# A change to a kernel

A Trainium2 kernel in raw Bass. Each change is traced through the code before it is run; then its result is given, and at the end why.

## The inputs

From the reference program:

~~~python
D_MODEL = 1024
BATCH = 1
SEQ = 256
DEPTH = 2
N_A_LAYERS = DEPTH // 2
N_B_LAYERS = DEPTH - N_A_LAYERS
D_FF = 2816
CHUNK = 128
GMLP_HALF = 2 * D_MODEL
GMLP_GROUPS = 16
GMLP_GROUP_DIM = GMLP_HALF // GMLP_GROUPS
N_HEADS = 8
QK_NOPE = 128
QK_ROPE = 64
V_DIM = 128
KV_RANK = 256
Q_RANK = 512
Q_BLOCK = 128
ROPE_THETA = 10000.0
RMS_EPS = 1e-6
LN_EPS = 1e-5
NEG_INF = -1e30
DEPTH_2 = 1
RET_HEADS = 4
RET_DK = 64
RET_DV = 128
RET_QK = RET_HEADS * RET_DK
RET_V = RET_HEADS * RET_DV
FOX_HEADS = 8
FOX_DH = 64
FOX_W = FOX_HEADS * FOX_DH
D_FF_2 = -(-8 * D_MODEL // (3 * 256)) * 256
ROPE_BASE = 10000.0
EPS = 1e-6
IN_SIZES = (RET_QK, RET_QK, RET_V, RET_V, FOX_W, FOX_W, FOX_W, FOX_HEADS, D_MODEL, D_MODEL)
IN_COLS = sum(IN_SIZES)
_drawn_inputs = setup_inputs
def setup_inputs(seed=0):
    out = dict(first_inputs(seed))
    for name, value in second_inputs(seed + 1).items():
        if name != "x":
            out[name + "_2"] = value
    return out
def setup_inputs(seed=0):
    import zlib
    import numpy as np
    out = dict(_drawn_inputs(seed))
    spreads = {}
    factors = {'ffn_post_g': 3.545,
     'mix_pre_g': 2.775,
     'gmlp_ln_g': 6.568,
     'gmlp_ln_b': 6.641,
     'gmlp_b_s': 4.179,
     'kv_norm_g': 4.416,
     'kv_a_norm_g': 4.601,
     'mla_q_norm_g': 8.0,
     'g_mix_2': 6.411,
     'g_ret_norm_2': 8.0,
     'g_fox_q_2': 8.0,
     'g_fox_k_2': 8.0,
     'g_ffn_2': 7.154}
    for name, (base, spread) in spreads.items():
        noise = np.random.default_rng([zlib.crc32(name.encode()), seed]).standard_normal(out[name].shape)
        drawn = base * np.exp(spread * noise) if base else spread * noise
        out[name] = __import__('jax').numpy.asarray(drawn.astype(out[name].dtype))
    for name, factor in factors.items():
        out[name] = (out[name] * factor).astype(out[name].dtype)
    return out
~~~

## The kernel

This version passes the check below. Parts that the changes do not touch are left out, as marked.

~~~python
from contextlib import ExitStack
import math
import numpy as np
import concourse.bass as bass
from concourse import mybir
ALU = mybir.AluOpType
ACT = mybir.ActivationFunctionType
AX_X = mybir.AxisListType.X
F32 = mybir.dt.float32
F32R = mybir.dt.float32r
I32 = mybir.dt.int32
P = 128
BANK = 512
SLOTS = 6
UNIT = 1024
RMS_EPS = 1e-6
LN_EPS = 1e-5
ROPE_BASE = 10000.0
# ... lines 19 to 22 left out
def shape_constants(s, rope, heads_r):
# ... lines 24 to 37 left out
    freq = (1.0 / (ROPE_BASE ** (np.arange(half, dtype=f) / f(half))).astype(f)).astype(f)
    ang = (np.arange(s, dtype=f)[:, None] * freq[None, :]).astype(f).astype(np.float64)
# ... lines 40 to 47 left out
def gate_up_tiles(gate, up, width):
    def tiled(w):
        stages, d, f = w.shape
        return w.reshape(stages, d // (2 * P), 2, P, f // width, width).transpose(0, 4, 1, 3, 2, 5)
    both = np.stack([tiled(gate), tiled(up)], axis=5)
    return np.ascontiguousarray(both.reshape(both.shape[:4] + (4 * width,)))
def laid_out(arrays):
    out = dict(arrays)
# ... lines 56 to 63 stand in the diff
    S, D = a["x"].shape[1:]
    TT = S // P
    KC = D // P
    F = a["ffn_w_down"].shape[2]
    NF = a["ffn_tiles"].shape[1]
    FT = F // NF
    HALF = a["gmlp_ln_g"].shape[-1]
    GROUPS = a["gmlp_w_s"].shape[1]
    GD = HALF // GROUPS
    R_KV = a["w_ukv"].shape[0]
    R_Q = a["mla_w_uq"].shape[1]
    ROPE = a["w_dkv"].shape[1] - R_KV
# ... lines 76 to 88 left out
    with ctx:
        def sb(name, shape, dt=F32):
            return ctx.enter_context(nc.sbuf_tensor(name, shape, dt))
        sems = {}
        def sem(name):
            if name not in sems:
                sems[name] = ctx.enter_context(nc.semaphore(name))
            return sems[name]
        raw = sb("raw", [P, SLOTS, UNIT])
        whi = sb("whi", [P, SLOTS, UNIT], F32R)
        wlo = sb("wlo", [P, SLOTS, UNIT], F32R)
# ... lines 100 to 109 left out
        gcol = sb("gcol", [P, P])
# ... lines 111 to 116 left out
        ps = ctx.enter_context(nc.psum_tensor("ps", [P, 8, BANK], F32))
        def view(at, *dims):
            n = math.prod(dims)
            v = arena[:, at:at + n]
            names = "abcd"[:len(dims)]
            if len(dims) == 1:
                return v
# ... lines 124 to 134 stand in the diff
        krope2 = view(640, TT, 2, ROPE)
        krt2 = view(12800, 2, S)
        knt = view(1152, H, S)
        v_mla = view(3200, TT, H * P)
        qlat = view(5248, TT, R_Q)
        qnt = view(6272, H, S)
        qrope = view(8320, TT, H, ROPE)
        qrt = view(9344, H // 2, S)
        rope_t = view(10368, 2, H * RH)
# ... lines 144 to 191 left out
        def root(name, scale, eps, n=1, signals=1, halves=1):
# ... lines 193 to 195 left out
        def pre(k, t):
# ... lines 197 to 226 left out
        raw_in = [sem(f"raw_in{i}") for i in range(SLOTS)]
# ... lines 228 to 251 left out
        def _(sp):
            use = [0] * SLOTS
            def take(s):
                use[s] += 1
                return use[s] - 1
            def load(s, n, dst, src):
                if not (isinstance(n, int) and n == 0):
                    sp.wait_ge(lo_done[s], n)
                sp.dma_start(dst, src).then_inc(raw_in[s], 16)
            def pair(s):
                return raw[:, s, :].rearrange("p (c n) -> p c n", c=2)
            def gate_up(s, n, tiles, j):
                load(s, n, raw[:, s, :], tiles[bass.ds(j, 1), s, :, :].rearrange("a p n -> p (a n)"))
            def rows(s, n, w, c):
                wc = w[:, bass.ds(c, 1), :].rearrange("p c n -> p (c n)")
                load(s, n, raw[:, s, :], wc)
            def chunked(w):
                return w.rearrange("(c p) n -> p c n", p=P)
            def ffn_first(tiles, slots=range(4)):
                for s in slots:
                    gate_up(s, take(s), tiles, 0)
            ffns = [0]
# ... lines 274 to 280 stand in the diff
                    for s in range(4):
                        gate_up(s, take(s), tiles, 1)
                ahead, behind = [n - 1 for n in use[:4]], [n - 1 for n in use[4:]]
                parts = len(between) + 1
                for part in range(parts):
                    with sp.Fori(1 + part * (NF - 2) // parts, 1 + (part + 1) * (NF - 2) // parts) as j:
                        for s in range(4):
                            gate_up(s, j + ahead[s], tiles, j + 1)
                        for f in range(2):
                            rows(4 + f, j + behind[f], down, j * 2 + f)
                    if part < len(between):
                        between[part]()
                for s in range(SLOTS):
                    use[s] += NF - 2
                xraw = extra(ffns[0])
                ffns[0] += 1
                for f in range(2):
                    sp.dma_start(xraw[:, f, :], down[:, 2 * NF - 2 + f, :]).then_inc(sem(f"end_in{f}"), 16)
                if following:
                    following()
# ... lines 301 to 305 left out
            def wide(w, col0, tiles):
                base = list(use)
                with sp.Fori(0, tiles) as i:
                    for s in range(4):
                        tile512(s, i + base[s], w, i * BANK + col0)
                for s in range(4):
                    use[s] += tiles
            def one_tile(w, col):
                return lambda: [tile512(s, take(s), w, col) for s in range(4)]
            def all_rows(slots, w):
                for c, s in enumerate(slots):
# ... lines 317 to 336 stand in the diff
            def load_post(g):
                k = posts[0]
                if k >= 2:
                    sp.wait_ge(sem("h_new"), 4 * (k - 1))
# ... lines 341 to 349 stand in the diff
                sp.dma_start(sin2[:], a["c_sin"].rearrange("(t p) d -> p t d", p=P)).then_inc(sem("rope2_in"), 16)
                sp.dma_start(bfor[:], a["b_forget_2"][0].partition_broadcast(P)).then_inc(sem("bfor_in"), 16)
            def load_ln(dst, src, half):
                cut = slice(half * HALF // 2, (half + 1) * HALF // 2)
                sp.dma_start(dst[:, cut], src[0, cut].partition_broadcast(P)).then_inc(sem("ln_in"), 16)
            w_in = chunked(a["gmlp_w_in"][0])
            ffn_rest(a["ffn_tiles"][0], a["ffn_w_down"][0, 0],
# ... lines 357 to 372 left out
            ffn(a["ffn_tiles"][1], a["ffn_w_down"][0, 1],
                (lambda: load_post(a["ffn_post_g"][0, 1]), lambda: load_post(a["ffn_post_g"][1, 0])), all_dkv)
            ukv = chunked(a["w_ukv"])
            def ukv_unit(i):
                s = UKV[i]
                w = ukv[:, i % 2, (i // 2) * UNIT:(i // 2 + 1) * UNIT]
                load(s, take(s), raw[:, s, :], w)
            ukv_unit(0)
            ukv_unit(1)
# ... lines 382 to 388 stand in the diff
                load(s, take(s), raw[:, s, 0:768], w)
            all_rows(WO, chunked(a["mla_w_o"][0]))
            w_in2 = chunked(a["w_in_2"][0])
            ffn(a["ffn_tiles"][3], a["ffn_w_down"][1, 1],
                (lambda: load_post(a["ffn_post_g"][1, 1]),), one_tile(w_in2, MIX2[0]))
            s = 4
            load(s, take(s), raw[:, s, 0:8 * KC].rearrange("p (c n) -> p c n", c=KC), w_in2[:, :, Z_F:Z_F + 8])
            def mix2_tiles(first, last):
                for n in range(first, last):
                    one_tile(w_in2, MIX2[n])()
            mix2_tiles(1, 3)
            sp.wait_ge(sem("h_new"), 24)
            sp.dma_start(upto, a["c_upto"]).then_inc(sem("cum_c_in"), 16)
            sp.dma_start(ones, a["c_ones"]).then_inc(sem("cum_c_in"), 16)
# ... lines 403 to 408 left out
            sp.dma_start(decay, a["c_decay"].rearrange("p (h n) -> p h n", h=HR)).then_inc(sem("decay_in"), 16)
            sp.dma_start(gret, a["g_ret_norm_2"][0].partition_broadcast(P)).then_inc(sem("gret_in"), 16)
            def selectors(pad, base):
                for e in range(2):
                    at_ = base[e]
                    sp.dma_start(pad[at_:at_ + 32, e::2, :], a["c_sel"][:, e::2, :]).then_inc(sem("sel_in"), 16)
            selectors(qpad, (64, 0))
            mix2_tiles(4, 7)
            sp.wait_ge(*sums("foxk", 1))
# ... lines 418 to 428 left out
            ffn(a["ffn_tiles"][4], a["w_down_2"][0])
            for n, (t, at, width) in enumerate(ENDS):
                sp.wait_ge(sem("h_new"), 29 + n)
                cut = slice(at, at + width)
                sp.dma_start(out[0, t * P:(t + 1) * P, cut], h[:, t, cut]).then_inc(sem("out_done"), 16)
            sp.wait_ge(sem("out_done"), 16 * len(ENDS))
        @block.gpsimd
        def _(pool):
# ... lines 437 to 443 left out
            step(nc.gpsimd.affine_select(out=ident[:], in_=ident[:], compare_op=ALU.is_ge, fill=0.0, base=0,
                                         pattern=[[-1, P]], channel_multiplier=1))
            nc.gpsimd.affine_select(out=ident[:], in_=ident[:], compare_op=ALU.is_ge, fill=0.0, base=0,
                                    pattern=[[1, P]], channel_multiplier=-1).then_inc(sem("ident_made"), 1)
# ... lines 448 to 455 stand in the diff
                if halves == 2:
                    step(nc.gpsimd.tensor_scalar(total, total, st("s_" + name)[:, 1:2], eps, ALU.add, ALU.add))
                else:
                    step(nc.gpsimd.tensor_scalar(total, total, scale, eps, ALU.mult, ALU.add))
# ... lines 460 to 462 left out
        def _(act):
            use = [0] * SLOTS
            seen = {}
            own = [0]
            def count(name, by=1):
                seen[name] = seen.get(name, 0) + by
                return seen[name]
            def high(s, n, gain=None, width=None, each=None):
                act.wait_ge(raw_in[s], n * 16 + 16)
                if not (isinstance(n, int) and n == 0):
                    act.wait_ge(slot_used[s], n)
                if gain is not None:
                    for c in range(2):
                        cut, k = slice(c * BANK, c * BANK + (width or BANK)), gain_col[gain] + 2 * s + c
                        ins = nc.scalar.activation(whi[:, s, cut], raw[:, s, cut], ACT.Copy, scale=gcol[:, k:k + 1])
                elif each is not None:
                    ins = nc.scalar.activation(whi[:, s, 0:width], raw[:, s, 0:width], ACT.Copy, scale=gcol[:, each:each + 1])
                else:
                    ins = nc.scalar.copy(whi[:, s, 0:width or UNIT], raw[:, s, 0:width or UNIT])
                ins.then_inc(hi_done[s], 1)
            def take(s):
                use[s] += 1
                return use[s] - 1
            def highs(slots, gain=None, width=None):
                for s in slots:
                    high(s, take(s), gain, width)
            def following(gain=None, width=None):
                return lambda s: high(s, take(s), gain, width)
# ... lines 491 to 495 left out
            def ffn_first(name, pre):
                more = following(name)
                act.wait_ge(*rooted(pre + "0"))
                tile0()
                gated_tile(0, pre)
                for s in range(3):
                    more(s)
                act.wait_ge(*rooted(pre + "1"))
# ... lines 504 to 510 stand in the diff
                def first_hidden(j=0):
                    act.wait_ge(sem("hid_full"), b + j + 1)
                    nc.scalar.copy(hthi[:].rearrange("p c n -> p (c n)"), ps[:, 6, :]).then_inc(sem("ht_high"), 1)
                def place_blocks(j):
                    act.wait_ge(sem("hid_blocks"), j + (turned + 1 - early))
                    for i in range(2):
                        for k in range(4):
                            out = hid_turned[32 * k:32 * k + 32, :].rearrange("p (ct i x) -> p i ct x", ct=4, i=4)[:, i]
                            ins = nc.scalar.copy(out, hid_blocks[32 * i:32 * i + 32, k * P:(k + 1) * P].rearrange(
                                "p (ct x) -> p ct x", ct=4))
                    ins.then_inc(sem("hid_turned"), 1)
                def turned_hidden(j):
                    act.wait_ge(sem("hid_direct"), j + (turned + 1 - early))
                    act.wait_ge(sem("hid_turned"), j + (turned + 1 - early))
                    nc.scalar.copy(hthi[:].rearrange("p c n -> p (c n)"), hid_turned).then_inc(sem("ht_high"), 1)
                def turned_tile(t):
# ... lines 527 to 531 left out
                    for f in range(2 * t):
                        act.wait_ge(*latest(4 + f))
                        nc.scalar.copy(hthi[:, f, cut], ps[:, 6 + f, 0:P]).then_inc(sem("ht_high"), 1)
                def tile(j, last=turned_hidden):
                    for s in range(3):
                        high(s, j + base[s], name)
                    act.wait_ge(slot_used[3], j + base[3])
# ... lines 539 to 541 left out
                    if last is turned_hidden:
                        place_blocks(j)
                        act.wait_ge(slot_used[5], j + base[5])
                        turned_hidden(j)
                    for s in (4, 5):
                        high(s, j + base[s])
                    if last is first_hidden:
                        first_hidden(j)
                if early:
                    first_hidden()
# ... lines 552 to 557 stand in the diff
                with act.Fori(2 if amid else 1, NF - 1) as j:
                    tile(j)
                for s in range(SLOTS):
                    use[s] += NF - 2
                n = count("ffns")
                xraw = extra(n - 1)
                for f in range(2):
                    act.wait_ge(sem(f"end_in{f}"), 16 * n)
                    nc.scalar.copy(xhi[:, f, :], xraw[:, f, :]).then_inc(sem("x_high"), 1)
# ... lines 567 to 584 left out
            def squares(src, name, t, part):
                if sum_before[name]:
                    act.wait_ge(sem("sum_ready"), sum_before[name])
                nc.scalar.activation(sq_out[:, 0:src.shape[-1]] if part is None
                                     else sq_out[:, part * BANK:(part + 1) * BANK], src, ACT.Square,
                                     scale=square_scale.get(name, 1.0), accum_out=st("s_" + name)[:, part or 0:(part or 0) + 1]).then_inc(sem("sum_ready"), 1)
# ... lines 591 to 640 left out
            def wide(pairs, gain, root, func, dst, then, opening, between=None):
                base = list(use)
                def tile(i, par, more, first=False):
                    def evacuate(t):
                        return nc.scalar.activation(dst(t, i * 1024 + par * BANK), ps[:, 4 + 2 * par + t, :], func,
                                                    scale=st(f"r_{root}{t}"))
                    if first:
                        act.wait_ge(*rooted(root + "0"))
                        tile0()
                        evacuate(0)
                    for s in range(3):
                        more(s)
                    if first:
                        act.wait_ge(*rooted(root + "1"))
                    act.wait_ge(slot_used[3], i * 2 + (base[3] + par))
                    for t in range(1 if first else 0, TT):
                        ins = evacuate(t)
                    ins.then_inc(sem("wide_read"), 1)
                    more(3)
                def more(i, par):
                    return lambda s: high(s, i * 2 + (base[s] + par), gain)
                tile(0, 0, more(0, 0), opening)
                tile(0, 1, more(0, 1))
                if between:
                    between()
                if pairs > 2:
                    with act.Fori(1, pairs - 1) as i:
                        for par in range(2):
                            tile(i, par, more(i, par))
                tile(pairs - 1, 0, more(pairs - 1, 0))
                for s in range(4):
                    use[s] += 2 * pairs - 1
                tile(pairs - 1, 1, then)
            act.dma_start(gcol[:, 0:row], a["gain_cols"]).then_inc(sem("gcol_in"), 16)
            act.wait_ge(sem("pool_own"), 1)
            nc.scalar.activation(st("table"), half_neg[:, 0:1], ACT.Silu)
# ... lines 677 to 691 stand in the diff
                act.wait_ge(sem(f"x_in{t}"), 16)
# ... lines 693 to 702 stand in the diff
            act.wait_ge(*rooted("pre_ffn001"))
# ... lines 704 to 723 stand in the diff
                               ).then_inc(sem("flip_high"), 1)
                if r < 2:
                    highs([4 + r])
                if r >= 2 and r < 7:
                    highs(W_OUT[2 * r + 2:2 * r + 4])
            done = latest(W_OUT[-1])
            after_rows("post_mix0", "pre_ffn01", done, following("ffn01"))
            ffn_first("ffn01", "pre_ffn01")
            highs([4, 5])
            rest = ffn_rest("ffn01", "pre_ffn01", following("kv", R_KV + ROPE))
# ... lines 734 to 737 left out
            def ckv_out(t):
                act.wait_ge(*rooted(f"pre_kv{t}"))
                nc.scalar.activation(ckv[:, t, :], ps[:, t, 0:R_KV + ROPE], ACT.Copy,
                                     scale=st(f"r_pre_kv{t}")).then_inc(sem("ckv_ready"), 1)
# ... lines 742 to 753 left out
            nc.scalar.copy(kthi[:, 8:10, :].rearrange("p c n -> p (c n)"), ps[:, 6, :]).then_inc(sem("flip_high"), 1)
            act.wait_ge(sem("krt_full"), 1)
            for e in range(2):
                own = slice(64 * e, 64 * e + 64)
                nc.scalar.copy(krt2[own, e, :], ps[own, 7, 0:S]).then_inc(sem("krt_ready"), 1)
# ... lines 759 to 775 left out
            rest = ffn_rest("ffn10", "pre_kv", following("mix1"))
# ... lines 777 to 779 left out
            def q_out(t):
                act.wait_ge(*rooted(f"pre_mix1{t}"))
                nc.scalar.activation(qlat[:, t, :], ps[:, 4 + t, :], ACT.Copy,
                                     scale=st(f"r_pre_mix1{t}")).then_inc(sem("qlat_ready"), 1)
# ... lines 784 to 819 left out
            def exponentials(kind, scale_of, probs, turned_probs, sums_of, after=None):
                for i in range(H + 1):
                    if i < H:
                        act.wait_ge(sem(kind + "_max_ready"), i + 1)
                        for t in range(TT):
                            blk = probs[:, i % 3, 0:P] if t == 0 else probs[:, i % 3, P:3 * P]
                            ins = nc.scalar.activation(blk, blk, ACT.Exp, bias=st(f"{kind}_nmax{i}", TT)[:, t:t + 1],
                                                       scale=scale_of(t), accum_out=sums_of(i, t))
# ... lines 828 to 857 left out
            rest = ffn_rest("ffn11", "pre_ffn11", following("mix2"))
# ... lines 859 to 866 left out
            def mix2_out(n, t, func=ACT.Copy):
                return nc.scalar.activation(z[:, t, MIX2[n]:MIX2[n] + BANK], ps[:, MIX2_BANK[n] + t, :], func,
                                            scale=st(f"r_pre_mix2{t}"))
# ... lines 870 to 884 left out
            for n in range(1, 4):
                for s in range(2):
                    more(s)
                if n == 3:
                    act.wait_ge(sem("f_turned"), 1)
                    for t in range(TT):
                        ins = nc.scalar.activation(st("f16", 32)[:, 16 * t:16 * t + 16], ps[:, 1, 16 * t:16 * t + 16], ACT.Copy,
                                                   scale=st(f"r_pre_mix2{t}"))
                    ins.then_inc(sem("f_ready"), 1)
                more(2)
                if n == 3:
                    act.wait_ge(sem("logf_x"), 1)
                    nc.scalar.activation(logf[:, 1, :], logf[:, 1, :], ACT.Exp, scale=-1.0).then_inc(sem("logf_e"), 1)
# ... lines 898 to 900 left out
                if n == 2:
                    act.wait_ge(*f_done)
                    nc.scalar.copy(f_t, ps[0:16, 0, 0:S]).then_inc(sem("f_read"), 1)
# ... lines 904 to 945 left out
            def fox_probs(i):
                act.wait_ge(sem("fox_pt_full"), i + 1)
                nc.scalar.copy(pt2_sb[:, i % 2, :], ps[:, 6, 0:3 * P]).then_inc(sem("fox_pt_ready"), 1)
# ... lines 949 to 1008 left out
        def _(dve):
# ... lines 1010 to 1015 left out
            def mark(ins):
                own[0] += 1
                ins.then_inc(sem("dve_own"), 1)
            def settle():
                dve.wait_ge(sem("dve_own"), own[0])
            def f32(x):
                return x.bitcast(F32)
            def low(s, n, gain=None, width=None, each=None):
                dve.wait_ge(hi_done[s], n + 1)
                if gain is not None:
                    for c in range(2):
                        cut, k = slice(c * BANK, c * BANK + (width or BANK)), gain_col[gain] + 2 * s + c
                        ins = nc.vector.scalar_tensor_tensor(out=wlo[:, s, cut], in0=raw[:, s, cut], scalar=gcol[:, k:k + 1],
                                                             in1=f32(whi[:, s, cut]), op0=ALU.mult, op1=ALU.subtract)
                elif each is not None:
                    ins = nc.vector.scalar_tensor_tensor(out=wlo[:, s, 0:width], in0=raw[:, s, 0:width],
                                                         scalar=gcol[:, each:each + 1], in1=f32(whi[:, s, 0:width]),
                                                         op0=ALU.mult, op1=ALU.subtract)
                else:
                    w = slice(0, width or UNIT)
                    ins = nc.vector.tensor_tensor(wlo[:, s, w], raw[:, s, w], f32(whi[:, s, w]), ALU.subtract)
                ins.then_inc(lo_done[s], 1)
            def take(s):
                use[s] += 1
                return use[s] - 1
            def lows(slots, gain=None, width=None):
                for s in slots:
                    low(s, take(s), gain, width)
            def following(gain=None, width=None):
                return lambda s: low(s, take(s), gain, width)
# ... lines 1046 to 1063 left out
            def ffn_first(name, pre):
                more = following(name)
                count("tile0_done")
                gated_tile(0, pre, count("silu_done"))
                for s in range(3):
                    more(s)
                gated_tile(1, pre, count("silu_done"))
                more(3)
# ... lines 1072 to 1078 stand in the diff
                    nc.vector.tensor_tensor(htlo[:].rearrange("p c n -> p (c n)"), ps[:, 6, :],
                                            f32(hthi[:]).rearrange("p c n -> p (c n)"), ALU.subtract
                                            ).then_inc(sem("ht_low"), 1)
# ... lines 1082 to 1096 left out
                def tile(j, turned=turned_hidden):
# ... lines 1098 to 1104 left out
                    if turned is turned_hidden:
                        hid_direct()
                        turned_hidden(j)
                    for s in (4, 5):
                        low(s, j + base[s])
                    if turned is first_hidden:
                        first_hidden(j)
                if first_turns[name]:
# ... lines 1113 to 1118 stand in the diff
                with dve.Fori(2 if amid else 1, NF - 1) as j:
                    tile(j)
                for s in range(SLOTS):
# ... lines 1122 to 1152 left out
            def renew(name, t, halves=(0, 1)):
                dve.wait_ge(*rooted(f"{name}{t}"))
                settle()
                for half in halves:
                    cut = slice(half * BANK, (half + 1) * BANK)
                    nc.vector.scalar_tensor_tensor(out=h[:, t, cut], in0=fg[:, t, cut], scalar=st(f"r_{name}{t}"),
                                                   in1=h[:, t, cut], op0=ALU.mult, op1=ALU.add).then_inc(sem("h_new"), 1)
# ... lines 1160 to 1216 left out
            def wide(pairs, gain, then):
                base = list(use)
                with dve.Fori(0, pairs - 1) as i:
                    for par in range(2):
                        for s in range(4):
                            low(s, i * 2 + (base[s] + par), gain)
                for s in range(4):
                    use[s] += 2 * pairs - 2
                for s in range(4):
                    low(s, take(s), gain)
                for s in range(4):
                    then(s)
# ... lines 1229 to 1249 left out
            k = gain_col["ffn00"]
            for s in range(4):
                for c, done in enumerate((sem("chunk_low"), lo_done[s])):
                    dve.wait_ge(sem("xt_high"), 2 * s + c + 1)
                    nc.vector.tensor_tensor(ktlo[:, 2 * s + c, :], xt[:, 2 * s + c, :], f32(kthi[:, 2 * s + c, :]), ALU.subtract
                                            ).then_inc(sem("xt_low"), 1)
                    if c:
                        dve.wait_ge(hi_done[s], take(s) + 1)
# ... lines 1258 to 1264 stand in the diff
            count("tile0_done")
            for s in range(3):
                more(s)
# ... lines 1268 to 1280 stand in the diff
                mark(nc.vector.tensor_scalar(whole, whole, ROUND, -ROUND, ALU.add, ALU.add))
                settle()
                src = ang
                for part in TWO_PI:
                    for t in range(TT):
                        mark(nc.vector.scalar_tensor_tensor(out=dst[:, t, :], in0=whole[:, t, :], scalar=-part,
                                                            in1=src[:, t, :], op0=ALU.mult, op1=ALU.add))
                    settle()
                    src = dst
# ... lines 1290 to 1297 stand in the diff
            V_TILES = HALF // BANK
            for k in range(2 * V_TILES):
                if k + 1 < 2 * V_TILES:
                    lows([0, 1, 2, 3], "mix0")
                else:
                    lows([0, 1, 2])
# ... lines 1304 to 1315 left out
                if V_TILES - 1 <= k < V_TILES - 1 + 2 * TT:
                    t, second = divmod(k - V_TILES + 1, 2)
# ... lines 1318 to 1320 left out
                    else:
                        dve.wait_ge(*rooted("ln"))
                        settle()
                        nc.vector.scalar_tensor_tensor(out=v_sb[:, t, :], in0=v_sb[:, t, :], scalar=st("r_ln")[:, t:t + 1],
                                                       in1=ln_b, op0=ALU.mult, op1=ALU.add).then_inc(sem("v_ready"), 1)
# ... lines 1326 to 1350 left out
            rest = ffn_rest("ffn01", "pre_ffn01", following("kv", R_KV + ROPE))
# ... lines 1352 to 1361 left out
            for t in range(TT):
                ins = nc.vector.tensor_tensor_reduce(out=fg[:, t, 0:R_KV], in0=ckv[:, t, 0:R_KV], in1=ckv[:, t, 0:R_KV],
                                                     scale=1.0, scalar=0.0, op0=ALU.mult, op1=ALU.add,
# ... lines 1365 to 1367 left out
            dve.wait_ge(sem("rope_ready"), 1)
# ... lines 1369 to 1395 left out
            rest = ffn_rest("ffn10", "pre_kv", following("mix1"))
# ... lines 1397 to 1426 left out
            def softmax(kind, probs, after, first):
# ... lines 1428 to 1434 left out
                def normed(i):
# ... lines 1436 to 1440 left out
                    nc.vector.tensor_scalar(probs[:, i % 3, P:3 * P], probs[:, i % 3, P:3 * P], rcp[:, 1:2], None,
                                            ALU.mult).then_inc(sem(kind + "_p_ready"), 1)
# ... lines 1443 to 1475 left out
            rest = ffn_rest("ffn11", "pre_ffn11", following("mix2"))
            after_ffn("post_ffn11", 5, rest)
            dve.wait_ge(raw_in[4], 16 * use[4] + 16)
# ... lines 1479 to 1513 left out
            nc.vector.scalar_tensor_tensor(out=logf[:, 1, :], in0=logf[:, 0, :], scalar=-1.0, in1=logf[:, 0, :],
                                           op0=ALU.mult, op1=ALU.max).then_inc(sem("logf_x"), 1)
# ... lines 1516 to 1556 left out
            def spread(e):
                nk, nq = (slice(64, 96), slice(96, 128)) if e == 0 else (slice(0, 32), slice(32, 64))
                nc.vector.tensor_scalar(kpad[nk, e::2, :], cumt[nk, :].unsqueeze(1).to_broadcast([32, 4, S]),
                                        -1.0, None, ALU.mult).then_inc(sem("bias_ready"), 1)
# ... lines 1561 to 1584 left out
            for t in range(TT):
                rt = ro_t[:, t, :].rearrange("p (h n) -> p h n", h=HR)
                nc.vector.tensor_tensor(rt, rt, st("r_ret")[:, HR * t:HR * (t + 1)].unsqueeze(2).to_broadcast([P, HR, P]),
                                        ALU.mult).then_inc(sem("ro_ready"), 1)
# ... lines 1589 to 1595 left out
            def fox_out(half):
# ... lines 1597 to 1602 left out
                for t in range(TT):
                    rcp = st("fox_rcp", TT * H)[:, t * H + half * 4:t * H + half * 4 + 4]
                    nc.vector.tensor_tensor(
                        z[:, t, Z_QF + half * S:Z_QF + (half + 1) * S].rearrange("p (h d) -> p h d", h=4),
                        ps[:, 7, t * S:(t + 1) * S].rearrange("p (h d) -> p h d", h=4),
                        rcp.unsqueeze(2).to_broadcast([P, 4, 64]), ALU.mult).then_inc(sem("fo_ready"), 1)
# ... lines 1609 to 1677 left out
        def _(pe):
# ... lines 1679 to 1696 left out
            def take(s):
                use[s] += 1
                return use[s] - 1
            def turn(bank, src, chunks=4):
                for c in range(chunks):
                    ins = nc.tensor.transpose(ps[:, bank, c * P:(c + 1) * P], src(c), ident[:])
                return ins
            def flip(t, src, banks=(6, 7), ready=None):
                for b, bank in enumerate(banks):
                    if ready:
                        ready(b)
                    turn(bank, lambda c: src(4 * b + c, t)).then_inc(sem("flip_full"), 1)
# ... lines 1709 to 1726 left out
            def opening(k, n_of, width=BANK, bank=4, between=None):
                base = seen["kt_ready"] - 2
                for t in range(TT):
                    for s in range(4):
                        made(s, n_of(s))
                        if s % 2 == 0:
                            pe.wait_ge(sem("kt_ready"), base + 2 * t + s // 2 + 1)
# ... lines 1734 to 1758 left out
            def end_rows(slots, chunks, k, turned=0):
                tail = range(chunks - 4, chunks)
                for t in range(TT):
# ... lines 1762 to 1767 left out
                    for half in range(2):
                        for c in tail[2:]:
                            if t == 0 and half == 0:
                                made(slots[c], take(slots[c]))
                                if turned:
                                    pe.wait_ge(sem("kt_ready"), turned)
# ... lines 1774 to 1786 left out
            def first_tile():
                for s in range(4):
                    n = take(s)
                    for c in range(2):
                        k = 2 * s + c
                        high, low = slot(s, lambda x: x[:, c * BANK:(c + 1) * BANK])
# ... lines 1793 to 1815 left out
            def ffn_rest(following=None, flip_free=None, down_free=None, amid=None, early=0, apart=False):
                b, b_ht = seen.get("hid_ready", 0), seen.get("ht_low", 0)
                base = [n - 1 for n in use[:4]] + [n + (1 if amid else 0) for n in use[4:]]
# ... lines 1819 to 1832 left out
                def gate_up(j, t):
                    for s in range(4):
                        made(s, j + base[s])
                        for c in range(2):
                            k = 2 * s + c
                            ins = product(ps[:, 4 + t, :], kt(k, t), slot(s, lambda x: x[:, c * BANK:(c + 1) * BANK]),
                                          k == 0, k == KC - 1)
                        if t:
                            ins.then_inc(slot_used[s], 1)
                    return ins
# ... lines 1843 to 1878 left out
                gate_up(last, 0).then_inc(sem("tile0_done"), 1)
# ... lines 1880 to 1905 left out
            def wide(pairs, k=None, between=None):
                base, b = list(use), seen.get("wide_read", 0)
                def tile(i, par, first=False):
                    pe.wait_ge(sem("wide_read"), i * 2 + (b + par + 1))
                    if first:
                        opening(k, lambda s: base[s])
                    else:
                        tile_product(lambda s: i * 2 + (base[s] + par), bank=4 + 2 * par)
                tile(0, 0, k is not None)
                tile(0, 1)
                if between:
                    between()
                with pe.Fori(1, pairs) as i:
                    for par in range(2):
                        tile(i, par)
                for s in range(4):
                    use[s] += 2 * pairs
                count("wide_read", 2 * pairs)
            def warm(n):
# ... lines 1925 to 1942 stand in the diff
                                           v_sb[:, :, g * GD:(g + 1) * GD], start=True, stop=True)
                ins.then_inc(sem("spatial_full"), 1)
            def gmlp_out(r):
# ... lines 1946 to 1970 left out
            pe.wait_ge(sem("kt_ready"), kt_base + GROUPS // 2 - 1)
# ... lines 1972 to 2016 left out
            ffn_rest(flip_free=(sem("knt_ready"), 4), down_free=(sem("v_read"), 2), following=4, amid=lambda: keys_values(1), early=first_turns["ffn10"])
# ... lines 2018 to 2070 left out
            def attention(kind, scores, output, probs, probs_ready, turned_probs, filler):
                def turn_probs(i):
# ... lines 2073 to 2075 left out
                    turn(6, lambda b: probs[:, i % 3, b * P:(b + 1) * P], 3).then_inc(sem(kind + "_pt_full"), 1)
# ... lines 2077 to 2341 left out
~~~

## The check

Each version is built for the chip and then run in the instruction-level simulator with its race detector on. The run must end, and the outputs must be finite and agree with the reference within bounds. A version can fail by a data race, a semaphore race, a deadlock, NaN or inf, wrong values, a read of memory that it has not written, or a refusal by the build. The simulator fills memory that was never written with NaN and refuses most reads of bytes that still belong to an earlier tile. The race detector takes semaphore waits and drains, with what follows from them, as order. Queue order serves between TensorE's matmuls and transposes, except in the row-tile case below; on another engine it does not order a compute instruction's write after an earlier compute instruction's read, whatever the distance. It also counts as data races, when nothing orders them, two engines on one PSUM bank and 32-partition quadrant, reads included; two matmuls from different row tiles of one tiling mode into one bank and quadrant; and two Pool instructions in which different Q7 cores both read or both write the same 16 partitions, the cores being counted from each operand's start partition. A wait on an engine's compute instruction covers its earlier compute instructions. Most reads of SBUF or PSUM bytes last written under another tensor's name are refused, padding included.

## Change 1, to the kernel above

~~~diff
--- before.py
+++ after.py
@@ -56,8 +56,11 @@
     gates, ups = (np.concatenate([out.pop(n).reshape(-1, *out[n2].shape[-2:]), out.pop(n2)])
                   for n, n2 in (("ffn_w_gate", "w_gate_2"), ("ffn_w_up", "w_up_2")))
     out["ffn_tiles"] = gate_up_tiles(gates, ups, 256)
-    out["x_turned"] = np.ascontiguousarray(out["x"][0].T.reshape(-1, P, out["x"].shape[1]).transpose(1, 0, 2))
+    turned = out["x"][0].T.reshape(-1, P, out["x"].shape[1]).transpose(1, 0, 2)
+    first = out["ffn_tiles"][0, 0].transpose(1, 0, 2).reshape(P, turned.shape[1], -1)
+    out["opening"] = np.ascontiguousarray(np.concatenate([turned, first], axis=2))
     out["gain_cols"] = np.ascontiguousarray(np.concatenate([out.pop(n).reshape(-1, P) for n in GAINS]).T)
+    out["gmlp_w_s"] = np.ascontiguousarray(out["gmlp_w_s"][0].transpose(2, 0, 1))
     out["positions"] = np.ascontiguousarray(out["positions"][0].reshape(-1, P).T)
     return out
 def build(nc, a, out):
@@ -124,11 +127,12 @@
             return v.rearrange(f"p ({' '.join(names)}) -> p {' '.join(names)}", **dict(zip(names[1:], dims[1:])))
         vu = view(0, TT, 2 * HALF)
         v_sb, u_sb = vu[:, :, 0:HALF], vu[:, :, HALF:2 * HALF]
-        ws_sb, wst = view(8192, GROUPS, P), view(10240, GROUPS, P)
+        wst = view(10240, GROUPS, P)
         ln_g, ln_b = view(12288, HALF), view(14336, HALF)
         freq = view(256, RH)
         posf = view(320, TT)
-        xt = view(4096, KC, S)
+        opened = view(4096, KC, S + 2 * FT)
+        xt, first_raw = opened[:, :, 0:S], opened[:, :, S:S + 2 * FT]
         ang, turns, red, whole = view(384, TT, RH), view(448, TT, RH), view(512, TT, RH), view(576, TT, RH)
         pos_i = sb("pos_i", [P, TT], I32)
         ckv = view(0, TT, R_KV + ROPE)
@@ -274,7 +278,7 @@
             def ffn_rest(tiles, w_down, between=(), following=None, second=None):
                 down = chunked(w_down)
                 if second:
-                    second(lambda s: gate_up(s, take(s), tiles, 1))
+                    second(tiles)
                 for f in range(2):
                     rows(4 + f, take(4 + f), down, f)
                 if not second:
@@ -317,20 +321,15 @@
                     rows(s, take(s), w, c)
             def tokens(t):
                 return a["x"][0, t * P:(t + 1) * P, :]
-            first = a["ffn_tiles"][0]
-            take(0)
-            for c, landed in enumerate((sem("chunk_in"), raw_in[0])):
-                cut = slice(c * BANK, (c + 1) * BANK)
-                sp.dma_start(xt[:, c, :], a["x_turned"][:, c, :]).then_inc(sem(f"xt_in{c}"), 16)
-                sp.dma_start(raw[:, 0, cut], first[0, 0, :, cut]).then_inc(landed, 16)
-            for s in range(1, 4):
-                sp.dma_start(xt[:, 2 * s:2 * s + 2, :], a["x_turned"][:, 2 * s:2 * s + 2, :]).then_inc(sem(f"xt_in{s + 1}"), 16)
-                gate_up(s, take(s), first, 0)
-            def second_tile(gate_up_slot):
+            for k in range(KC):
+                sp.dma_start(opened[:, k, :], a["opening"][:, k, :]).then_inc(raw_in[k // 2] if k % 2 else sem(f"chunk_in{k // 2}"),
+                                                                            16)
+            def second_tile(tiles):
                 for s in range(4):
-                    gate_up_slot(s)
-                    if s in (1, 2):
-                        sp.dma_start(h[:, s - 1, :], tokens(s - 1)).then_inc(sem(f"x_in{s - 1}"), 16)
+                    use[s] = 2
+                    gate_up(s, 0, tiles, 1)
+                    if s < 2:
+                        sp.dma_start(h[:, s, :], tokens(s)).then_inc(sem(f"x_in{s}"), 16)
                 sp.dma_start(freq, a["c_freq"]).then_inc(sem("pos_in"), 16)
                 sp.dma_start(pos_i[:], a["positions"]).then_inc(sem("pos_in"), 16)
             posts = [0]
@@ -341,9 +340,8 @@
                 sp.dma_start(gpost[:, k % 2, :], g.partition_broadcast(P)).then_inc(sem(f"gpost_in{k % 2}"), 16)
                 posts[0] += 1
             def load_ws(half):
-                sp.wait_ge(sem("rope_ready"), 1)
                 g = slice(half * GROUPS // 2, (half + 1) * GROUPS // 2)
-                sp.dma_start(ws_sb[:, g, :], a["gmlp_w_s"][0, g].rearrange("g t c -> t g c")).then_inc(sem("ws_in"), 16)
+                sp.dma_start(wst[:, g, :], a["gmlp_w_s"][:, g, :]).then_inc(sem("ws_in"), 16)
             def load_constants():
                 sp.dma_start(mask[:], a["c_mask"]).then_inc(sem("mask_in"), 16)
                 sp.dma_start(cos2[:], a["c_cos"].rearrange("(t p) d -> p t d", p=P)).then_inc(sem("rope2_in"), 16)
@@ -382,7 +380,7 @@
             ffn_first(a["ffn_tiles"][2])
             ffn_rest(a["ffn_tiles"][2], a["ffn_w_down"][1, 0],
                      (lambda: load_post(a["mix_post_g"][1]),), one_tile(chunked(a["mla_w_dq"][0]), 0),
-                     lambda gate_up_slot: [gate_up_slot(s) for s in range(4)] + [ukv_unit(2), ukv_unit(3)])
+                     lambda tiles: [gate_up(s, take(s), tiles, 1) for s in range(4)] + [ukv_unit(2), ukv_unit(3)])
             uq = chunked(a["mla_w_uq"][0])
             for i, s in enumerate(UQ):
                 w = uq[:, i % 4, (i // 4) * 768:(i // 4 + 1) * 768]
@@ -448,8 +446,8 @@
             for name, n, scale, eps, signals, halves in roots:
                 if name == "post_ffn000":
                     pool.wait_ge(sem("ws_in"), 32)
-                    nc.gpsimd.affine_select(out=ws_sb, in_=ws_sb, compare_op=ALU.is_ge, fill=0.0, base=0,
-                                            pattern=[[0, GROUPS], [-1, P]], channel_multiplier=1
+                    nc.gpsimd.affine_select(out=wst, in_=wst, compare_op=ALU.is_ge, fill=0.0, base=0,
+                                            pattern=[[0, GROUPS], [1, P]], channel_multiplier=-1
                                             ).then_inc(sem("ws_masked"), 1)
                 pool.wait_ge(*sums(name, signals))
                 total = st("s_" + name)[:, 0:n]
@@ -504,7 +502,7 @@
                 act.wait_ge(slot_used[3], use[3])
                 gated_tile(1, pre)
                 more(3)
-            def ffn_rest(name, pre, then=None, amid=None):
+            def ffn_rest(name, pre, then=None, amid=None, opened=None):
                 base, b = [n - 1 for n in use], seen.get("hid_full", 0)
                 early = first_turns[name]
                 turned = seen.get("hid_turned", 0)
@@ -552,6 +550,8 @@
                 else:
                     place_blocks(0)
                     turned_hidden(0)
+                if opened:
+                    opened()
                 if amid:
                     tile(1, first_hidden)
                     amid()
@@ -677,15 +677,12 @@
             k = gain_col["ffn00"]
             for s in range(4):
                 for c, done in enumerate((sem("chunk_high"), hi_done[s])):
-                    act.wait_ge(sem(f"xt_in{s + 1 if s else c}"), 16)
+                    act.wait_ge(*((raw_in[s], 16) if c else (sem(f"chunk_in{s}"), 16)))
                     nc.scalar.copy(kthi[:, 2 * s + c, :], xt[:, 2 * s + c, :]).then_inc(sem("xt_high"), 1)
-                    if s or c:
-                        act.wait_ge(raw_in[s], 16)
-                    else:
+                    if s == c == 0:
                         act.wait_ge(sem("gcol_in"), 16)
-                        act.wait_ge(sem("chunk_in"), 16)
                     cut = slice(c * BANK, (c + 1) * BANK)
-                    nc.scalar.activation(whi[:, s, cut], raw[:, s, cut], ACT.Copy, scale=gcol[:, k + 2 * s + c:k + 2 * s + c + 1]
+                    nc.scalar.activation(whi[:, s, cut], first_raw[:, 2 * s + c, :], ACT.Copy, scale=gcol[:, k + 2 * s + c:k + 2 * s + c + 1]
                                          ).then_inc(done, 1)
                 take(s)
             def x_squares(t):
@@ -693,10 +690,10 @@
                 squares(h[:, t, :], f"pre_ffn00{t}", t, None)
             first_done, more = latest(3), following("ffn00")
             more(0)
+            x_squares(0)
             more(1)
-            x_squares(0)
+            x_squares(1)
             more(2)
-            x_squares(1)
             act.wait_ge(*rooted("pre_ffn000"))
             tile0()
             gated_tile(0, "pre_ffn00", 2)
@@ -704,20 +701,15 @@
             act.wait_ge(*first_done)
             gated_tile(1, "pre_ffn00", 2)
             more(3)
-            highs([4, 5])
+            highs([4])
+            row5 = take(5)
             def rotations():
                 act.wait_ge(sem("ang_ready"), 2)
                 nc.scalar.activation(rcos[:], turns, ACT.Sin)
                 nc.scalar.activation(rsin[:], red, ACT.Sin).then_inc(sem("rope_ready"), 1)
-            rest = ffn_rest("ffn00", "pre_ffn00", following("mix0"), rotations)
+            rest = ffn_rest("ffn00", "pre_ffn00", following("mix0"), rotations, lambda: high(5, row5))
             after_ffn("post_ffn00", "pre_mix0", rest)
-            def spatial_weights():
-                for r in range(GROUPS // 4):
-                    act.wait_ge(sem("wst_full"), r + 1)
-                    nc.scalar.copy(wst[:, 4 * r:4 * r + 4, :].rearrange("p g t -> p (g t)"), ps[:, r, :]
-                                   ).then_inc(sem("wst_ready"), 1)
-            wide(4, "mix0", "pre_mix0", ACT.Gelu_apprx_tanh, lambda t, c: vu[:, t, bass.ds(c, BANK)], following(), True,
-                 spatial_weights)
+            wide(4, "mix0", "pre_mix0", ACT.Gelu_apprx_tanh, lambda t, c: vu[:, t, bass.ds(c, BANK)], following(), True)
             for r in range(GROUPS // 2):
                 act.wait_ge(sem("flip_full"), count("flip_full"))
                 nc.scalar.copy(kthi[:, 2 * r:2 * r + 2, :].rearrange("p c n -> p (c n)"), ps[:, 6 + r % 2, :]
@@ -1072,7 +1064,7 @@
                 if not first_turns[name]:
                     hid_turn(seen["silu_done"])
                     hid_direct()
-            def ffn_rest(name, pre, then=None, amid=None):
+            def ffn_rest(name, pre, then=None, amid=None, opened=None):
                 base, b, b_ht = [n - 1 for n in use], seen["silu_done"] - 2, seen.get("ht_high", 0)
                 def first_hidden(j=0):
                     dve.wait_ge(sem("ht_high"), b_ht + j + 1)
@@ -1113,6 +1105,8 @@
                     first_hidden()
                 else:
                     turned_hidden(0)
+                if opened:
+                    opened()
                 if amid:
                     tile(1, first_hidden)
                     amid()
@@ -1258,7 +1252,7 @@
                     else:
                         dve.wait_ge(sem("chunk_high"), s + 1)
                     cut = slice(c * BANK, (c + 1) * BANK)
-                    nc.vector.scalar_tensor_tensor(out=wlo[:, s, cut], in0=raw[:, s, cut],
+                    nc.vector.scalar_tensor_tensor(out=wlo[:, s, cut], in0=first_raw[:, 2 * s + c, :],
                                                    scalar=gcol[:, k + 2 * s + c:k + 2 * s + c + 1],
                                                    in1=f32(whi[:, s, cut]), op0=ALU.mult, op1=ALU.subtract).then_inc(done, 1)
             more = following("ffn00")
@@ -1268,13 +1262,8 @@
             for t in range(TT):
                 gated_tile(t, "pre_ffn00", count("silu_done"), 2)
             more(3)
-            lows([4, 5])
-            dve.wait_ge(sem("pos_in"), 32)
-            mark(nc.vector.tensor_copy(posf, pos_i[:]))
-            settle()
-            for t in range(TT):
-                mark(nc.vector.tensor_scalar(ang[:, t, :], freq, posf[:, t:t + 1], None, ALU.mult))
-            settle()
+            lows([4])
+            row5 = take(5)
             def reduced(quarter, dst):
                 mark(nc.vector.tensor_scalar(whole, ang, 1.0 / (2.0 * math.pi), quarter, ALU.mult, ALU.add))
                 settle()
@@ -1290,8 +1279,16 @@
                 mark(nc.vector.tensor_scalar(dst, dst, quarter * 2.0 * math.pi, PI_DOWN, ALU.add, ALU.min))
                 settle()
                 nc.vector.tensor_scalar(dst, dst, -PI_DOWN, None, ALU.max).then_inc(sem("ang_ready"), 1)
-            reduced(0.25, turns)
-            rest = ffn_rest("ffn00", "pre_ffn00", following("mix0"), lambda: reduced(0.0, red))
+            def first_angles():
+                low(5, row5)
+                dve.wait_ge(sem("pos_in"), 32)
+                mark(nc.vector.tensor_copy(posf, pos_i[:]))
+                settle()
+                for t in range(TT):
+                    mark(nc.vector.tensor_scalar(ang[:, t, :], freq, posf[:, t:t + 1], None, ALU.mult))
+                settle()
+                reduced(0.25, turns)
+            rest = ffn_rest("ffn00", "pre_ffn00", following("mix0"), lambda: reduced(0.0, red), first_angles)
             after_ffn("post_ffn00", 0, rest)
             count("tile0_done")
             mv = st("mv", 16).rearrange("p (k two) -> p k two", two=2)
@@ -1925,18 +1922,14 @@
                 for _ in range(n):
                     nc.tensor.matmul(ps[:, 0, 0:P], fg[:, 1, 0:P], fg[:, 1, 0:P], start=True, stop=True)
             pe.wait_ge(sem("warm_ready"), 1)
-            warm(20)
+            warm(12)
             first_tile()
             pe.wait_ge(sem("ident_made"), 1)
             ffn_rest(1, early=first_turns["ffn00"], apart=True)
-            def spatial_weights():
-                pe.wait_ge(sem("ws_masked"), 1)
-                for r in range(GROUPS // 4):
-                    turn(r, lambda c: ws_sb[:, 4 * r + c, :]).then_inc(sem("wst_full"), 1)
-            wide(4, 1, spatial_weights)
+            wide(4, 1)
             pe.wait_ge(sem("v_ready"), TT)
             pe.wait_ge(sem("wide_read"), 2 + 7)
-            pe.wait_ge(sem("wst_ready"), 4)
+            pe.wait_ge(sem("ws_masked"), 1)
             def spatial(r):
                 for g in (2 * r, 2 * r + 1):
                     ins = nc.tensor.matmul(ps[:, 4 + r % 2, (g % 2) * S:(g % 2) * S + S], wst[:, g, :],
~~~

### Trace

1. The hunks in order.
- Host: `opening` packs x turned with tile 0, and `gmlp_w_s` is pre-transposed.
- Views: `ws_sb` goes, `opened` is at arena 4096, and `first_raw` and `xt` are parts of it.
- SP `ffn_rest`: `second` now receives `tiles`.
- SP opening: eight DMAs into `opened`, on `chunk_in0..3` and `raw_in[0..3]`. `second_tile` loads tile 1 with n = 0.
- `load_ws`: writes `wst` and loses its wait on `rope_ready`. The third FFN's lambda is adapted.
- Pool: the mask is applied to `wst`, with its signs turned.
- ACT: an `opened` hook, new opening waits, reordered `x_squares`, slot 5 moved, and the `wst` copies removed.
- DVE: the same hook, `first_raw` as input, and slot 5 plus the angles moved.
- PE: warm 12, weight transposes removed, and a wait on `ws_masked`.

2. Host shapes. `turned` is (128, 8, 256). `ffn_tiles[0, 0]` is (4, 128, 1024). Transposed and reshaped it is (128, 8, 512), where index k is slot k//2, half k%2. `np.concatenate([turned, first], axis=2)` gives (128, 8, 768), and `opened[:, k, :]` is 256 + 2*256 = 768 wide. DVE and ACT read `first_raw[:, 2 * s + c, :]`, the half that `raw[:, s, cut]` held. The values match.

3. Spatial weights. Before, ws was [t, g, c], masked to t - c >= 0, then transposed to [c, g, t]. Now the host gives [c, g, t], and the mask is `pattern=[[0, GROUPS], [1, P]], channel_multiplier=-1`, so t - c >= 0 with c on the partition. `GROUPS = a["gmlp_w_s"].shape[1]` still reads 16 from (128, 16, 128). Equal values again.

4. Arena. `opened` is 4096 + 8*768 = 10240, exactly where `wst` starts; `wst` ends at 12288, where `ln_g` starts. `vu` covers 0 to 8192, overlapping `opened`, but ACT writes it only in `wide`. By then the first tile's high and low parts have been consumed through PE and the roots. No printed early view lies in 10240..12288. `extra` and the hidden scratch are left out, so their place is not judged.

5. `wst` ordering. Both SP DMAs raise `ws_in`, and Pool waits `sem("ws_in"), 32`, the full total. Pool increments `ws_masked`, and PE waits for 1 before the spatial matmuls. `wst_full` and `wst_ready` lose their increments and their waits together. Pool touches SBUF only, which is legal.

6. Moved slot 5. ACT runs `row5 = take(5)` = 0 before `ffn_rest`, so base[5] is 0 as before, and `high(5, 0)` waits raw_in[5] >= 16 only. DVE then runs `low(5, 0)`, waiting hi_done[5] >= 1. ACT issues `opened()` before `tile(1, first_hidden)`, and DVE does the same. ACT's `rotations` waits `ang_ready` 2: one comes from `first_angles`, the other from DVE's amid after its tile 1. DVE's tile 1 needs nothing that ACT issues after `rotations`. `pos_in` is issued in `second_tile` with no wait before it. No cycle shows in the printed lines.

7. Counts on slots 0 to 3. SP sets `use[s] = 2`, so `ahead[s]` is 1. At j = 1 the load waits lo_done[s] >= 2, after tile 1's low part. A middle trip, j = 5, waits 6; the last, j = 9, waits 10. ACT's tile 1 is n = 1 and waits raw_in[s] >= 32. One opening DMA plus one tile-1 DMA gives 32. Totals agree.

8. Is the raw buffer free for tile 1? `gate_up(s, 0, tiles, 1)` calls `load` with n = 0, and `if not (isinstance(n, int) and n == 0)` skips the `lo_done` wait. Tile 0 no longer lives in `raw`, and its readers use `first_raw`. The bytes of `raw[:, s, :]` therefore have no earlier access, and the skipped wait costs nothing as a data guard.

9. Did that wait guard anything else? Before, tile 1's load waited lo_done[s] >= 1. That came after ACT had passed raw_in[s] >= 16, so only one DMA at a time was outstanding on raw_in[s]. Now SP issues, for s = 0:
- `opened[:, 1, :]`, +16 on raw_in[0];
- after the remaining opening DMAs, `raw[:, 0, :]`, +16 on raw_in[0].
`ffn_rest` begins with `second(tiles)`, and `second_tile` starts straight with `gate_up`. Neither printed body holds a wait between the two. The same holds for s = 1, 2 and 3; for s = 3 the two DMAs are separated only by the loads of slots 0 to 2 and of h.

10. Who waits in between? ACT has `act.wait_ge(*((raw_in[s], 16) if c else (sem(f"chunk_in{s}"), 16)))`, then copies `xt[:, 2s+1, :]` and reads `first_raw[:, 2s+1, :]`. With both DMAs in flight, value 16 can be made of, say, 10 increments from the opening chunk and 6 from the tile-1 load. Does SP's single queue save it? The Trainium skill's DMA page says that completion is not FIFO per issuing engine, and that two DMAs in flight sharing one semaphore can let a wait pass before the first has landed. It asks for one semaphore per in-flight slot. Different increments can therefore meet this wait, and nothing stops tile 1's from doing so.

11. The even chunks. `chunk_in{s}` takes one DMA each, so those waits are clean. `x_in0` and `x_in1` are single too. `pos_in` takes two DMAs but is waited at its total of 32. Only raw_in[0..3] carries a partial wait.

12. Remaining places. PE's warm 12 touches only bank 0 and `fg`. Before `spatial`, PE waits wide_read 2 + 7, which covers banks 4 and 5. DVE's `low` for n = 1 follows hi_done[s] >= 2, which follows raw_in at 32. These close.

13. Weighing. Layout, masking, slot counts and removed handshakes hold. The fault is the tile-1 load raising raw_in[s] without waiting for the consumer of its first 16. ACT's wait at 16 is then ambiguous. The same ambiguity leaves the reads of `opened` odd chunks without sure order after their DMA, but its root is the shared semaphore, so a semaphore race is expected to be named first. Simulated values would likely be right if DMAs happened to finish in order.

Verdict before the run: it fails with a semaphore race (chance of passing: 22 in 100).

### Result

The version failed with a semaphore race.

~~~text
SemaphoreRace: Activation (I-1384) waits for semaphore $100 raw_in0 >= 16, which can be met by SP (I-53) (incremented it to 16) and also by SP (I-60) (incremented it to 32): on hardware the wait may pass after either.
~~~

## Trying a fix

Steps 9 and 10 found it: Activation I-1384 is ACT's wait for 16 on raw_in0 ($100), SP I-53 the opening DMA of k = 1, SP I-60 tile 1's load of slot 0. An SP wait for the first landing must separate each such pair, all four slots.

~~~diff
--- before.py
+++ after.py
@@ -328,4 +328,5 @@
                 for s in range(4):
                     use[s] = 2
+                    sp.wait_ge(raw_in[s], 16)
                     gate_up(s, 0, tiles, 1)
                     if s < 2:
~~~

Tile 1's increment now follows the increments that ACT's wait for 16 counts, so it cannot stand in for them. All eight opening DMAs are issued before SP's first new wait, so no cycle arises, and the counts stay 16 and 32. The remaining risk is a hidden second fault, likely around `load_ws`, which writes `wst` without its old wait on `rope_ready` beside views that are left out. Chance of passing: 80 in 100.

The patched version passed the check.

The run confirms that one SP wait per slot closes the race on all four; it was not run on a chip. The patch cures the fault. Against "must separate", step 10's one semaphore per in-flight slot would serve too. The patch instead makes each tile-1 load, and whatever SP issues after it, wait for that slot's odd opening chunk to land, though for no compute. The feared fault around `load_ws` did not show.

## Why change 1 failed

The deciding rule is on the DMA page of the Trainium skill: completion is not FIFO per issuing engine, and two DMAs in flight on one semaphore can let a wait pass early. Before the change, the tile-1 load's wait for `lo_done[s]` >= 1 protected these lines, since it follows the reader's wait. An increment ordered after those that a wait counts is safe, and the patch restores that order. A chip could read the odd chunks of `xt` and `first_raw` before they land; not run there.

The trace in hindsight. The verdict before the run was right. Steps 8 to 10 decided it and hold. Step 4's doubt on `extra` and the hidden scratch rests on left-out lines. Since the patched version keeps the arena layout, the mask, `wst` and the moved slot 5 and passes, the check settles that doubt in the simulator only.

To carry over. When a load's wait is dropped because its destination buffer is free, check whether that wait also kept a second DMA from raising a semaphore on which a reader still waits for the first DMA's count. The second increment is safe if it is ordered after the reader's wait or after the first DMA's increments.
